# A change to a kernel

A Trainium2 kernel in raw Bass. Each change is traced through the code before it is run; then its result is given, and at the end why.

## The inputs

From the reference program:

~~~python
D_MODEL = 2048
BATCH = 1
SEQ = 256
DEPTH = 2
CHUNK = 64
N_MEM = 256
HEAD_DIM = 64
A_HEADS = 16
A_LEFT_CHUNKS = 8
A_BAND = (A_LEFT_CHUNKS + 1) * CHUNK
REL_CLIP = 128
B_HEADS = 16
B_KV_HEADS = 2
B_GROUP = B_HEADS // B_KV_HEADS
B_WINDOW = 128
B_LEFT_CHUNKS = B_WINDOW // CHUNK - 1
ROPE_THETA = 10000.0
A_W = A_HEADS * HEAD_DIM
B_QW = B_HEADS * HEAD_DIM
B_KW = B_KV_HEADS * HEAD_DIM
ATT_IN = 3 * A_W + B_QW + 2 * B_KW
ATT_OUT = A_W + B_QW
D_RNN = D_MODEL
RNN_BLOCKS = 16
RNN_BLOCK_W = D_RNN // RNN_BLOCKS
RNN_CONV = 4
LRU_C = 8.0
XA_HEADS = 4
XA_HEAD_DIM = 128
XA_W = XA_HEADS * XA_HEAD_DIM
D_FF = 5632
FFN_CONV = 3
EPS = 1e-6
N_ATT = (DEPTH + 1) // 2
N_REC = DEPTH // 2
kernel_name = "hybrid_chunked_relpos_swa_sink_rglru_convffn"
~~~

The reference program's inputs, by name, type and shape:

~~~text
x: float32 [1, 256, 2048]
mem: float32 [1, 256, 2048]
att_norm: float32 [1, 2048]
att_w_in: float32 [1, 2048, 4352]
att_a_qnorm: float32 [1, 64]
att_a_knorm: float32 [1, 64]
att_a_relbias: float32 [1, 16, 257]
att_b_qnorm: float32 [1, 64]
att_b_knorm: float32 [1, 64]
att_b_sinks: float32 [1, 16]
att_w_out: float32 [1, 2048, 2048]
rec_norm: float32 [1, 2048]
rec_w_in: float32 [1, 2048, 4096]
rec_conv_w: float32 [1, 4, 2048]
rec_conv_b: float32 [1, 2048]
rec_gate_a_w: float32 [1, 16, 128, 128]
rec_gate_a_b: float32 [1, 2048]
rec_gate_x_w: float32 [1, 16, 128, 128]
rec_gate_x_b: float32 [1, 2048]
rec_lambda: float32 [1, 2048]
rec_w_out: float32 [1, 2048, 2048]
mem_norm: float32 [2048]
xa_norm: float32 [2, 2048]
xa_wq: float32 [2, 2048, 512]
xa_wkv: float32 [2, 2048, 1024]
xa_qnorm: float32 [2, 128]
xa_knorm: float32 [2, 128]
xa_wo: float32 [2, 512, 2048]
ffn_norm: float32 [2, 2048]
ffn_w_up: float32 [2, 2048, 11264]
ffn_conv_w: float32 [2, 3, 11264]
ffn_conv_b: float32 [2, 11264]
ffn_w_down: float32 [2, 5632, 2048]
~~~

## The kernel

This version passes the check below. Parts that the changes do not touch are left out, as marked.

~~~python
import concourse.bass as bass
from concourse import mybir
from contextlib import ExitStack
import numpy as np
P = 128
D_MODEL, SEQ, N_MEM = 2048, 256, 256
KT = D_MODEL // P
TT = SEQ // P
CHUNK, HEAD_DIM = 64, 64
A_HEADS, B_HEADS, B_KV_HEADS, REL_CLIP = 16, 16, 2, 128
XA_HEADS, XA_DIM = 4, 128
XA_W = XA_HEADS * XA_DIM
A_W = A_HEADS * HEAD_DIM
D_FF = 5632
FT = D_FF // P
# ... lines 16 to 18 left out
SLOTS = 4
UE = 1024
COLS = 512
NEG = -1e30
SQ = 32
TOK_DOWN = FT // 2
X_TURNS = {8: (0, 0), 9: (0, 1), 10: (1, 0), 11: (1, 1)}
U_FULL = KT // 2
# ... lines 27 to 41 left out
HALO, RUN = 4, 4 + CHUNK
UP_ITER = FT // 4
MOVES = 16 * 16
FIRST_UNITS = [(b, u) for u in range(U_FULL - 2) for b in range(2)] + [(b, u) for b in range(2) for u in (U_FULL - 2, U_FULL - 1)]
FIRST_SQUARES = {1: (0,), 2: (1,), 3: (2, 3), 4: (4,), 5: (5, 6), 6: (7,)}
FIRST_ADDS = {5: ((0, 2, 2),), 7: ((4, 6, 2),), 8: ((0, 4, 2),), 9: ((0, 1, 1),)}
MEM_SUMS = {1: (0,), 2: (1, 2), 3: (3,)}
# ... lines 49 to 62 stand in the diff
        self.sem, self.n, self.i, self.per, self.at = sem, 0, None, 0, 0
# ... lines 64 to 69 left out
    def link(self, eng, ins):
        self.need(eng, self.mark(ins))
    def enter(self, i, per):
        self.i, self.per, self.at = i, per, self.n
# ... lines 74 to 76 left out
def trunk(nc, t):
    F, R = mybir.dt.float32, mybir.dt.float32r
    ALU, ACT, X = mybir.AluOpType, mybir.ActivationFunctionType, mybir.AxisListType.X
    ctx = ExitStack()
    with ctx:
        top = [(nc.sbuf_base + 63) // 64 * 64]
        def at(name, offset, shape, dt=F):
            return nc.alloc_sbuf_tensor_at(name, [P] + shape, dt, offset=offset)
        def size(shape):
            n = 4
            for s in shape:
                n *= s
            return (n + 31) // 32 * 32
# ... lines 90 to 93 left out
        def sem(name):
            return ctx.enter_context(nc.semaphore(name))
        XT = top[0]
        xT = sb("xT", [KT, SEQ])
        XG = top[0]
        xg_hl = sb("xg_hl", [KT, 2, SEQ], R)
        xg_hi, xg_lo = xg_hl[:, :, 0, :], xg_hl[:, :, 1, :]
        raw = sb("raw", [SLOTS, UE])
# ... lines 102 to 105 left out
        a_hi, a_lo = a_hl[:, :, 0, :], a_hl[:, :, 1, :]
# ... lines 107 to 110 left out
        FFN = top[0]
        UT, ZT = FFN, FFN + size([4, 4, RUN])
        u_t = sb("u_t", [4, 4, RUN])
        z_t = sb("z_t", [4, 4, RUN])
        y_up = at("y_up", UT, [TT, COLS])
# ... lines 116 to 122 left out
        u_sum = at("u_sum", top[0], [COLS])
# ... lines 124 to 128 left out
        fconv = sb("fconv", [FT * 2 * 4])
# ... lines 130 to 183 left out
        g_rec = at("g_rec", R2 + 8192, [4, SEQ])
# ... lines 185 to 196 stand in the diff
        raw_full = [sem(f"raw_full{s}") for s in range(SLOTS)]
        hi_done, lo_done, pe_unit = sem("hi_done"), sem("lo_done"), sem("pe_unit")
# ... lines 199 to 202 left out
        gate_w_in, fconv_in = sem("gate_w_in"), sem("fconv_in")
# ... lines 204 to 215 left out
        proj_free = sem("proj_free")
# ... lines 217 to 220 left out
        tap_done, mid_done, conv_done, gelu_done = sem("tap_done"), sem("mid_done"), sem("conv_done"), sem("gelu_done")
        g_ready, g_hi, g_lo = sem("g_ready"), sem("g_hi"), sem("g_lo")
# ... lines 223 to 227 left out
        ry_ready, ry_hi, ry_lo = sem("ry_ready"), sem("ry_hi"), sem("ry_lo")
# ... lines 229 to 242 stand in the diff
                        ("rec", N_REC), ("out1", N_OUT), ("xq1", N_XQ), ("xo1", N_XO), ("up1", N_UP), ("down1", N_DOWN)):
            first[name] = c + (EXTRA if name in AFTER else 0)
# ... lines 245 to 264 stand in the diff
                    if x[0] == "t":
# ... lines 266 to 288 stand in the diff
        for name, k in (("out0", N_BLOCKS), ("xo0", N_BLOCKS), ("down0", 4), ("rec", 16), ("out1", N_BLOCKS),
                        ("xo1", N_BLOCKS), ("down1", N_BLOCKS)):
            fblock[name] = n
# ... lines 292 to 327 left out
        def split_lo(dve, c, i=None, per=0):
            s = c % SLOTS
            dve.wait_ge(hi_done, times(c + 1, i, per))
            nc.vector.tensor_tensor(w_lo[:, s, :], raw[:, s, :], w_hi[:, s, :].bitcast(F),
                                    ALU.subtract).then_inc(lo_done, 1)
        def paired_hi(act, e):
# ... lines 334 to 344 stand in the diff
            act.wait_ge(pe_unit, e - SLOTS + 1)
            nc.scalar.activation(w_hi[:, s, cols], src, ACT.Copy).then_inc(hi_done, 1)
        def paired_lo(dve, e):
# ... lines 348 to 354 stand in the diff
            nc.vector.tensor_tensor(w_lo[:, s, cols], src, w_hi[:, s, cols].bitcast(F), ALU.subtract).then_inc(lo_done, 1)
        def feature_unit(pe, c, k0, nk, hi, lo, bank, start, stop, middle=None):
# ... lines 357 to 366 left out
        def pair_part(pe, c, k0, ks, x, bank, start, stop, i=None, per=0, ready=None, done=True):
# ... lines 368 to 384 left out
        def pair_unit(pe, c, k0, x, bank, start, stop, i=None, per=0, ready=None):
            pair_part(pe, c, k0, range(4), x, bank, start, stop, i, per, ready)
        def sum_part(pe, c, ks, x, bank, ready, done=True):
# ... lines 388 to 398 left out
        def token_unit(pe, c, k0, nk, hi, lo, bank, start, stop, ready=None, bank_free=None, i=None, per=0):
            s, n = c % SLOTS, UE // nk
            if c == 0:
                pe.wait_ge(hi_half, 1)
            else:
                pe.wait_ge(hi_done, times(c + 1, i, per))
            for k in range(nk):
                if ready:
                    ready(k0 + k)
                if c == 0 and k == 1:
                    pe.wait_ge(hi_done, 1)
                for tt in range(TT):
                    if bank_free and k == 0:
                        bank_free(tt)
                    for q, a in enumerate((hi, lo)):
                        nc.tensor.matmul(ps[:, bank + tt, 0:n], a[:, k0 + k, tt * P:tt * P + P], w_hi[:, s, k * n:k * n + n],
                                         start=start and k == 0 and q == 0, stop=False)
            pe.wait_ge(lo_done, times(c + 1, i, per))
            for k in range(nk):
                for tt in range(TT):
                    last = nc.tensor.matmul(ps[:, bank + tt, 0:n], hi[:, k0 + k, tt * P:tt * P + P], w_lo[:, s, k * n:k * n + n],
                                            start=False, stop=stop and k == nk - 1)
            last.then_inc(pe_unit, 1)
# ... lines 422 to 472 left out
        def _(sp):
# ... lines 474 to 502 left out
            def units(c0, c1, before=0):
                with sp.Fori(c0 // SLOTS, c1 // SLOTS) as i:
                    for s in range(SLOTS):
                        sp.wait_ge(lo_done, i * SLOTS + (s + 1 - SLOTS + before))
# ... lines 507 to 536 stand in the diff
            sp.wait_ge(xsq_ready, SQ_BEFORE["xo1"] + N_BLOCKS)
            for b in range(4):
                if b:
                    units(x_moved + (b - 1) * SLOTS, x_moved + b * SLOTS, EXTRA)
                for a in range(4):
# ... lines 542 to 548 stand in the diff
                    sp.dma_start(t["out_t"][n, tt, :, :], x_tok[:, n, tt, :]).then_inc(out_done, 16)
            sp.wait_ge(out_done, 16 * 4 * TT)
# ... lines 551 to 567 left out
        def column(buf, index, i=None, per=0):
            if i is None or isinstance(i, int):
                index = times(index, i, per)
# ... lines 571 to 575 left out
        AFTER = {"out0": XA0, "xo0": FFN0, "out1": XA1, "xo1": FFN1}
        UNITS = {"out0": U_BLOCK, "out1": U_BLOCK, "xo0": U_XA_OUT, "xo1": U_XA_OUT}
# ... lines 578 to 591 left out
        def _(pe):
# ... lines 593 to 668 left out
            def values(g):
                pe.wait_ge(pT_act, g + 1)
                if g == 4:
                    pe.wait_ge(bv2_ready, 1)
                for j in range(4):
                    o, pair = 3 * head_of(j) * P, 2 * g + j // 2
                    for kt in range(TT):
                        val = v[:, kt, pair * P:(pair + 1) * P] if g < 4 else bv2[:, kt, (g - 4) // 2, :, :].rearrange("p e d -> p (e d)")
                        last = nc.tensor.matmul(ps[:, 4 + j % 2, (j // 2) * SEQ + kt * P:(j // 2 + 1) * SEQ], val,
                                                probsT[:, o + 2 * kt * P:o + (2 + kt) * P],
                                                start=kt == 0, stop=kt == 1, skip_group_check=True)
                last.then_inc(o_ps, 1)
# ... lines 681 to 820 left out
            def product(e, cols, form, bank, start, stop, low):
# ... lines 822 to 824 left out
                    return nc.tensor.matmul(ps[:, bank, :], x_hi, w_lo[:, s, cols], start=False, stop=stop)
# ... lines 826 to 832 stand in the diff
                    return a_hi[:, 2 * u + k, tok], a_lo[:, 2 * u + k, tok]
# ... lines 834 to 843 stand in the diff
# ... lines 844 to 846 left out
                for x, products in enumerate(work):
# ... lines 848 to 851 left out
                    for cols, form, bank in products:
                        done = product(e + x, cols, form, bank, False, end and bank >= 4, True)
# ... lines 854 to 875 stand in the diff
                for tt in range(TT):
                    tok = slice(tt * P, (tt + 1) * P)
# ... lines 878 to 882 left out
            def down_section():
                def value_there(k):
                    if k % 4 == 0:
# ... lines 886 to 895 stand in the diff
                    for tt in range(TT):
                        o = (f % 2) * SEQ + tt * P
                        last = nc.tensor.transpose(ps[:, 4 + f // 2, o:o + P], y_up[:, tt, f * P:(f + 1) * P], ident[:, :])
# ... lines 899 to 944 left out
        def _(act):
# ... lines 946 to 1222 left out
            def rec_step(i, u):
# ... lines 1224 to 1256 left out
                    A(flat(g_rec[:, :, :]), flat(g_rec[:, :, :]), ACT.Gelu_apprx_tanh).then_inc(gp_ready, 1)
# ... lines 1258 to 1274 stand in the diff
                    scaled_hi(k, REC, xg_h)
            def down_section():
# ... lines 1277 to 1288 stand in the diff
                        split_hi(act, e)
# ... lines 1290 to 1297 stand in the diff
                c0 = first["rec"]
# ... lines 1299 to 1337 left out
        def _(dve):
# ... lines 1339 to 1696 left out
            def x_turn(tt, half):
                ks = slice(half * KT // 2, (half + 1) * KT // 2)
                V.transpose(x_turned[:, :, tt, ks, :].rearrange("p a k j -> p k a j"),
                            xT[:, ks, tt * P:(tt + 1) * P].rearrange("p k (a i) -> p k a i", a=4)).then_inc(xz_ready, 1)
            def tile_adds(n):
                for tt in range(TT):
# ... lines 1703 to 1714 stand in the diff
                V.tensor_tensor(s4, a12, s2, ALU.add).then_inc(form_made, 1)
# ... lines 1716 to 1743 stand in the diff
                if part == 1:
                    ch.link(dve, V.tensor_tensor(u_sum[:, :], u_sum[:, :], ps[:, 7, :], ALU.add))
                    V.tensor_tensor(x_tok[:, n0, 1, :], x_tok[:, n0, 1, :], u_sum[:, :], ALU.add)
                    ch.link(dve, V.tensor_tensor(x_tok[:, n1, 1, :], x_tok[:, n1, 1, :], u_sum[:, :], ALU.subtract))
                if part == 2:
                    x = x_tok[:, n1, :, :]
                    ins = V.tensor_tensor(x, x, ps[:, 5, :].unsqueeze(1).to_broadcast([P, TT, COLS]), ALU.add)
                    ins.then_inc(sum_done, 1)
                    dve.wait_ge(sum_done, q + 1)
            def last_section():
                c0 = first["down1"]
                for e in range(c0 + SLOTS, END + SLOTS):
# ... lines 1756 to 1762 stand in the diff
                        dve.wait_ge(pe_unit, done + 1)
# ... lines 1764 to 1775 left out
            def rec_block(i, q):
# ... lines 1777 to 1779 left out
                part = 2 * (q % 2)
# ... lines 1781 to 1795 left out
            def rec_scan(i, u):
# ... lines 1797 to 1816 left out
                if u == 13:
                    dve.wait_ge(ry_hi, times(1, i, 1))
                    V.tensor_tensor(pair_tiles(a_lo, 0, 4, i, 4), u_rec[:, :, :], pair_tiles(a_hi, 0, 4, i, 4).bitcast(F),
                                    ALU.subtract).then_inc(ry_lo, 1)
            def rec_work(i, u):
                if u in (0, 4, 8) or (u == 12 and not isinstance(i, int)):
                    rec_block(i, u // U_BLOCK + 1)
# ... lines 1824 to 1853 stand in the diff
                    x = xT[:, 4 * n + k, :].rearrange("p (c i) -> p c i", i=SQ)
                    last = V.tensor_tensor(x, x, u_dn[:, :, :, k, :].rearrange("p t a i -> p (t a) i"), ALU.add)
                last.then_inc(proj_free, 1)
# ... lines 1857 to 1860 left out
            def x_lo(tiles):
                dve.wait_ge(proj_free, fblock["down0"] + 2 + tiles[0] // 4 + 1)
# ... lines 1863 to 1865 left out
            def down_section():
# ... lines 1867 to 1878 stand in the diff
                        paired_lo(dve, e)
# ... lines 1880 to 1886 left out
                    for j in range(2):
                        if now - j in TURNED_HI:
                            k = 4 * TURNED_HI[now - j] + 2 * j
# ... lines 1890 to 1895 stand in the diff
# ... lines 1896 to 1927 left out
        def _(pool):
# ... lines 1929 to 1976 left out
            def out_section(name):
# ... lines 1978 to 1980 left out
                with pool.Fori(0, N_BLOCKS // 2) as i:
                    ch.enter(i, 2)
                    for q in range(2):
# ... lines 1984 to 1986 left out
                        if n in (FFN0, FFN1):
                            total, squares = by_tile_order(total), [by_chunk(x) for x in squares]
# ... lines 1989 to 2000 left out
            def halos(l):
# ... lines 2002 to 2008 left out
                def halo(i, half):
                    pool.wait_ge(ut_in, times(MOVES * (2 * l * UP_ITER + half + 1), i, 2 * MOVES))
                    one = ones[:, 0:24].rearrange("p (a k n) -> p a k n", a=3, k=4)
                    G.tensor_tensor(u_t[:, 1:4, :, HALO - 2:HALO], u_t[:, 0:3, :, RUN - 2:RUN], one, ALU.mult).then_inc(halo_done, 1)
                with pool.Fori(0, UP_ITER) as i:
                    for half in range(2):
# ... lines 2015 to 2049 stand in the diff
                pool.dma_start(gate_w[:, :, :, :], src).then_inc(gate_w_in, 16)
# ... lines 2051 to 2053 left out
            out_section("out0")
# ... lines 2055 to 2062 stand in the diff
            gate_inputs(None)
# ... lines 2064 to 2072 left out
def _stream(inp):
# ... lines 2074 to 2080 left out
    def pairs(w, n, swap=False):
# ... lines 2082 to 2089 left out
    parts = [qk[[U_FULL * b + u for b, u in FIRST_UNITS]], qk[len(FIRST_UNITS):], blocks(w_in[:, 4 * A_W:], 4, 2 * P),
             blocks(w_in[:, 3 * A_W:4 * A_W], 2, COLS), blocks(w_in[:, 2 * A_W:3 * A_W], 2, COLS),
             blocks(a["xa_wkv"][0], 2, COLS), blocks(a["xa_wkv"][1], 2, COLS), blocks(a["att_w_out"][0], 4, 2 * P)]
    for l in range(2):
# ... lines 2094 to 2100 left out
        woven = np.stack([(xo if kind == "x" else up)[j] for kind, j in WOVEN])
        parts += [xq, woven, up[len(WOVEN) - N_XO:]]
# ... lines 2103 to 2111 stand in the diff
def _by_tile(v):
    v = v.reshape(-1, v.shape[-1] // P, P)
    return v.transpose(2, 1, 0)
def _arrays(inp):
# ... lines 2116 to 2132 left out
    order = np.array([0, 2, 1, 3])
# ... lines 2134 to 2164 left out
~~~

## The check

Each version is built for the chip and then run in the instruction-level simulator with its race detector on. The run must end, and the outputs must be finite and agree with the reference within bounds. A version can fail by a data race, a semaphore race, a deadlock, NaN or inf, wrong values, a read of memory that it has not written, or a refusal by the build. The simulator fills memory that was never written with NaN and refuses most reads of bytes that still belong to an earlier tile.

## Change 1, to the kernel above

~~~diff
--- before.py
+++ after.py
@@ -49,14 +49,18 @@
 XO_BANK = (0, 4, 2, 6, 0, 2, 0, 2)
 UP_BANK = (4, 6)
 PAIR_ORDER = \
-    [[("c", u) for u in range(6, 12)] + [x for j in range(4) for x in (("s", j), ("c", 12 + 2 * j), ("c", 13 + 2 * j))]
-     + [("s", 4), ("c", 20), ("s", 5), ("c", 21)],
-     [("c", u) for u in range(6, 12)] + [x for j in range(4) for x in (("s", j), ("c", 12 + 2 * j), ("c", 13 + 2 * j))]
-     + [("s", 4), ("c", 20), ("s", 5), ("c", 21)],
-     [("c", u) for u in range(6, 9)] + [x for j in range(6) for x in (("s", j), ("c", 9 + 2 * j), ("c", 10 + 2 * j))] + [("c", 21)]]
-PAIRS = [sum(kind == "s" for kind, _ in order) for order in PAIR_ORDER]
-LAYER_FORMS = [PAIRS[0], max(PAIRS[1:])]
-FORMS_AT = [[0, 2, 14], [0, 2, 14, 40][:LAYER_FORMS[1] // 2]]
+    [[("c", u) for u in range(5, 11)] + [x for j in range(4) for x in (("s", j), ("c", 11 + 2 * j), ("c", 12 + 2 * j))]
+     + [("s", 4), ("c", 19), ("c", 20), ("c", 21)],
+     [("a", u) for u in range(5, 16)] + [("c", 16)] + [x for j in range(5) for x in ((j % 2 and "d" or "s", j), ("c", 17 + j))]
+     + [("b", u) for u in range(5, 16)],
+     [("c", u) for u in range(7, 13)] + [x for j in range(6) for x in ((j % 2 and "d" or "s", j), ("c", 13 + j))]
+     + [("c", 19), ("d", 6), ("c", 20), ("c", 21)],
+     [("c", u) for u in range(8, 11)] + [x for j in range(8) for x in ((j % 2 and "d" or "s", j), ("c", 11 + j))] + [("c", u) for u in range(19, 22)]]
+PAIRS = [sum(kind in "sd" for kind, _ in order) for order in PAIR_ORDER]
+LAYER_PAIRS = [PAIRS[0] + PAIRS[1], PAIRS[2] + PAIRS[3]]
+LAYER_FORMS = [max(PAIRS[:2]), max(PAIRS[2:])]
+FORM_BATCHES = [(n + 1) // 2 for n in LAYER_FORMS]
+FORMS_AT = [[0, 2, 14], [0, 2, 14, 38]]
 XQ_ORDER = [(0, 0), (1, 0), (0, 1), (2, 0), (1, 1), (3, 0), (2, 1), (3, 1)]
 class Chain:
     def __init__(self, sem):
@@ -185,12 +189,13 @@
         gate_w = at("gate_w", R2 + 12288, [2, 4, P])
         x_turned = at("x_turned", AR + size([FT - 9, 2, SEQ]), [4, TT, KT, SQ])
         x_tok = at("x_tok", XT, [4, TT, COLS])
-        t_in = [at("t_in0", XG + size([PAIRS[0], 4, 2, P]), [2, UE]), at("t_in1", FFN + 2 * size([4, 4, RUN]), [2, UE])]
-        t_raw = at("t_raw", ZT, [UE])
+        t_in = [at("t_in0", XG + 24576, [2, UE]), at("t_in1", FFN + 2 * size([4, 4, RUN]), [2, UE])]
+        t_raw = [at("t_raw0", XG + size([LAYER_FORMS[0], 4, 2, P]), [UE]), at("t_raw1", ZT, [UE])]
+        assert size([LAYER_FORMS[0], 4, 2, P]) + 4 * UE <= 24576
         s_f = [at(f"s_f{l}", XG, [LAYER_FORMS[l], 4, 2, P]) for l in range(2)]
         s_hl = [at(f"s_hl{l}", XG, [LAYER_FORMS[l], 4, 2, P], R) for l in range(2)]
-        dn_sum = at("dn_sum", XG + size([PAIRS[0] - 1, 4, 2, P]), [COLS])
-        y_dn = at("y_dn", XG + size([PAIRS[0], 4, 2, P]), [TT, COLS])
+        y_part = at("y_part", XG + 24576, [TT, COLS])
+        dn_sum = [u_sum, at("dn_sum", XG + 24576 + 4096, [COLS])]
         a_f = [s_f[l][:, :, :, :, :].rearrange("p a (k t) h n -> p (a k) t h n", t=TT) for l in range(2)]
         cross = at("cross", AR + size([FT - 1, 2, SEQ]), [2, SEQ])
         ps = ctx.enter_context(nc.psum_tensor("ps", [P, 8, COLS], F))
@@ -229,14 +234,15 @@
         sp_exp, sp_done = sem("sp_exp"), sem("sp_done")
         xz_ready, x_tok_in, tile_ps, tile_done = sem("xz_ready"), sem("x_tok_in"), sem("tile_ps"), sem("tile_done")
         dn_out, dz_ready, du_in, dt_ps = sem("dn_out"), sem("dz_ready"), sem("du_in"), sem("dt_ps")
+        part_ready = sem("part_ready")
         out_done = sem("out_done")
         form_made, form_hi, form_lo = sem("form_made"), sem("form_hi"), sem("form_lo")
         t_loaded = [sem(f"t_loaded{s}") for s in range(2)]
         t_added = [sem(f"t_added{s}") for s in range(2)]
-        wsum_ready, p1_out, sum_done = sem("wsum_ready"), sem("p1_out"), sem("sum_done")
+        wsum_ready, third_ready, p1_out, sum_done = sem("wsum_ready"), sem("third_ready"), sem("p1_out"), sem("sum_done")
         chains = {n: Chain(sem(f"{n}_self")) for n in ("act", "dve", "pool")}
-        EXTRA, AFTER = 2 * PAIRS[0], ("rec", "out1", "xq1", "xo1", "up1", "down1")
-        assert EXTRA % SLOTS == 0 and PAIRS[0] % 2 == 0
+        EXTRA, AFTER = 2 * LAYER_PAIRS[0], ("rec", "out1", "xq1", "xo1", "up1", "down1")
+        assert EXTRA % SLOTS == 0
         first = {}
         c = 0
         for name, n in (("tok", N_TOK), ("mem", N_MEMP), ("out0", N_OUT), ("xq0", N_XQ), ("xo0", N_XO), ("up0", N_UP), ("down0", N_DOWN),
@@ -245,20 +251,25 @@
             assert c % SLOTS == 0
             c += n
         N_UNITS = c
-        GROUPS, SPLIT, RAW_OF, WSUM_SPLIT, SPLIT_OF, SUM_BEFORE = [], {}, {}, {}, {}, {}
+        GROUPS, SPLIT, RAW_OF, WSUM_SPLIT, SPLIT_OF, SUM_BEFORE, ADDING = [], {}, {}, {}, {}, {}, []
+        GROUP_FROM, HALF = [], set()
         n = 0
         for g, order in enumerate(PAIR_ORDER):
-            if g < 2:
-                e = first["down0"] if g == 0 else first["down1"]
+            if g % 2 == 0:
+                e = first["down1" if g else "down0"]
                 c = e - (EXTRA if g else 0)
+            GROUP_FROM.append(e)
             steps = []
             for kind, u in order:
                 steps.append((kind, u, e, n))
-                parts = [("w", c), ("w", c + 1)]
-                if kind == "s":
+                parts = [("w", c)] if kind in "ab" else [("w", c), ("w", c + 1)]
+                if kind in "sd":
                     parts = [("w", c), ("h", c + 1), ("t", n, 0), ("t", n, 1)]
                     RAW_OF[n] = c
                     SUM_BEFORE[e] = n
+                    ADDING.append(2 if kind == "s" else 1)
+                    if kind == "s":
+                        HALF.add(c + 1)
                     n += 1
                 for j, x in enumerate(parts):
                     SPLIT[e + j] = x
@@ -266,23 +277,29 @@
                         WSUM_SPLIT[x[1], x[2]] = e + j
                     else:
                         SPLIT_OF[x[1]] = e + j
-                e, c = e + len(parts), c + 2
-            if g == 0:
-                PAIR_END = e
-                for j in range(2 * TOK_DOWN):
-                    SPLIT[e + j] = ("w", c + j)
-                    SPLIT_OF[c + j] = e + j
-                assert e + 2 * TOK_DOWN == first["rec"]
+                c += 1 if kind in "ab" else 2
+                e += len(parts)
             GROUPS.append(steps)
+            if g == 1:
+                assert e == first["rec"]
         assert c == N_UNITS
         END = e
+        PAIR_END = GROUP_FROM[1]
         STEP0 = [sum(PAIRS[:g]) for g in range(len(PAIRS))]
         LAST_STEP = [STEP0[g] + PAIRS[g] - 1 for g in range(len(PAIRS))]
-        ADDS_AT = {e + b + SLOTS: (2 * q + b, e + b) for q in range(2) for _, u, e, _ in GROUPS[1 + q] if u == TOK_DOWN - 1 for b in range(2)}
-        SUMS_FROM = [max(e for e, x in ADDS_AT.items() if x[0] == 1) + 1, WSUM_SPLIT[LAST_STEP[2], 1] + SLOTS]
-        TURN_AT = {PAIR_END - 2: 0, PAIR_END + 8: 1, PAIR_END + TOK_DOWN - 1: 2}
-        ADD_AT = {PAIR_END + 7: 0, PAIR_END + 15: 1, PAIR_END + TOK_DOWN + 7: 2}
-        TURNED_HI = {at_unit + 1: n for at_unit, n in ADD_AT.items()}
+        LAST_SPLIT = [WSUM_SPLIT[n, 1] for n in LAST_STEP]
+        FIRST_OF = [[min(u for kind, u, _, _ in steps if kind in ("c", "ab"[b])) for b in range(2)] for steps in GROUPS]
+        LAST_OF = [[max(e + b * (kind == "c") for kind, u, e, _ in steps if kind in ("c", "ab"[b])) for b in range(2)] for steps in GROUPS]
+        def adds_until(n):
+            return 16 * sum(ADDING[m] for m in range(n % 2, n + 1, 2))
+        def thirds_until(n):
+            return ADDING[:n + 1].count(1)
+        ADDS_AT = {LAST_OF[2 + q][b] + SLOTS: (2 * q + b, LAST_OF[2 + q][b]) for q in range(2) for b in range(2)}
+        SUMS_FROM = [max(e for e, x in ADDS_AT.items() if x[0] == 1) + 1, LAST_SPLIT[3] + SLOTS]
+        TAIL = max(e for kind, _, e, _ in GROUPS[1] if kind == "c") + 2
+        TURN_AT = {PAIR_END - 2: 0, PAIR_END + 8: 1, TAIL: 2}
+        ADD_AT = {PAIR_END + 7: 0, PAIR_END + 15: 1, TAIL + 7: 2}
+        TURNED_HI = {TAIL + 2: 0, TAIL + 4: 1, TAIL + 8: 2}
         SUMS_AT = {SUMS_FROM[q] + j: (q, j) for q in range(2) for j in range(3)}
         fblock = {}
         n = 0
@@ -334,11 +351,13 @@
             s, x, l = e % SLOTS, SPLIT[e], int(e >= first["rec"])
             cols = slice(COLS if x[0] == "h" else 0, UE)
             if x[0] == "t" and x[2] == 0:
-                act.wait_ge(t_added[x[1] % 2], 32 * (x[1] // 2 + 1))
+                act.wait_ge(t_added[x[1] % 2], adds_until(x[1]))
+                if ADDING[x[1]] == 1:
+                    act.wait_ge(third_ready, thirds_until(x[1]))
                 src = t_in[l][:, x[1] % 2, :]
             elif x[0] == "t":
                 act.wait_ge(wsum_ready, 2 * x[1] + 2)
-                src = t_raw[:, :]
+                src = t_raw[l][:, :]
             else:
                 act.wait_ge(raw_full[x[1] % SLOTS], 16 * (x[1] // SLOTS + 1))
                 src = raw[:, x[1] % SLOTS, cols]
@@ -348,7 +367,7 @@
             s, x, l = e % SLOTS, SPLIT[e], int(e >= first["rec"])
             cols = slice(COLS if x[0] == "h" else 0, UE)
             if x[0] == "t":
-                src = t_raw[:, :] if x[2] else t_in[l][:, x[1] % 2, :]
+                src = t_raw[l][:, :] if x[2] else t_in[l][:, x[1] % 2, :]
             else:
                 src = raw[:, x[1] % SLOTS, cols]
             dve.wait_ge(hi_done, e + 1)
@@ -507,30 +526,33 @@
                         unit(s, i * SLOTS + s)
             def sums_first(n, l):
                 c, z = RAW_OF[n], n % 2
-                if n >= STEP0[l] + 2:
+                if n >= STEP0[2 * l] + 2:
                     sp.wait_ge(lo_done, WSUM_SPLIT[n - 2, 0] + 1)
                     sp.wait_ge(wsum_ready, 2 * (n - 2) + 1)
                 sp.dma_start(t_in[l][:, z, 0:COLS], t["w_stream"][c, :, 0:COLS]).then_inc(t_loaded[z], 16)
-                sp.dma_start(t_in[l][:, z, COLS:UE], t["w_stream"][c + 1, :, COLS:UE]).then_inc(t_loaded[z], 16)
+                if ADDING[n] == 2:
+                    sp.dma_start(t_in[l][:, z, COLS:UE], t["w_stream"][c + 1, :, COLS:UE]).then_inc(t_loaded[z], 16)
             def down_units(l, c0, c1, steps):
-                for n in steps[:2]:
-                    sums_first(n, l)
                 for c in range(c0, c1):
                     old = c - SLOTS
+                    if c == c0 + (0 if l else 8):
+                        if l == 0:
+                            sp.wait_ge(pe_unit, first["down0"])
+                        for n in steps[:2]:
+                            sums_first(n, l)
                     sp.wait_ge(lo_done, SPLIT_OF.get(old, old + (EXTRA if l else 0)) + 1)
                     for n in steps:
                         if old in (RAW_OF[n], RAW_OF[n] + 1):
                             sp.wait_ge(wsum_ready, 2 * n + 2)
                         if c == RAW_OF[n] + 6 and n + 2 in steps:
                             sums_first(n + 2, l)
-                    if c - 1 in RAW_OF.values():
+                    if c in HALF:
                         sp.dma_start(raw[:, c % SLOTS, COLS:UE], t["w_stream"][c, :, COLS:UE]).then_inc(raw_full[c % SLOTS], 16)
                     else:
                         unit(c % SLOTS, c)
             units(4 * SLOTS, first["down0"])
-            sp.wait_ge(pe_unit, first["down0"])
             rec0 = first["rec"] - EXTRA
-            down_units(0, first["down0"], rec0 + SLOTS, list(range(PAIRS[0])))
+            down_units(0, first["down0"], rec0 + SLOTS, list(range(LAYER_PAIRS[0])))
             x_moved = first["up1"] - EXTRA + 6 * SLOTS
             units(rec0 + SLOTS, x_moved, EXTRA)
             sp.wait_ge(xz_ready, len(X_TURNS))
@@ -542,7 +564,7 @@
                     sp.dma_start(x_tok[SQ * a:SQ * a + SQ, b, :, :].rearrange("p t n -> p (t n)"),
                                  x_turned[SQ * b:SQ * b + SQ, a, :, :, :].rearrange("p t k j -> p (t k j)")).then_inc(x_tok_in, 16)
             units(x_moved + 3 * SLOTS, first["down1"] - EXTRA, EXTRA)
-            down_units(1, first["down1"] - EXTRA, N_UNITS, list(range(STEP0[1], len(RAW_OF))))
+            down_units(1, first["down1"] - EXTRA, N_UNITS, list(range(LAYER_PAIRS[0], len(RAW_OF))))
             for n in range(4):
                 for tt in range(TT):
                     sp.wait_ge(tile_done, TT * n + tt + 1)
@@ -826,7 +848,7 @@
                 nc.tensor.matmul(ps[:, bank, :], x_hi, w_hi[:, s, cols], start=start, stop=False)
                 return nc.tensor.matmul(ps[:, bank, :], x_lo, w_hi[:, s, cols], start=False, stop=False)
             def paired(g, u, e, n):
-                l, begin, end = int(g > 0), n == STEP0[g], n == LAST_STEP[g]
+                l, begin, end = g // 2, n == STEP0[g], n == LAST_STEP[g]
                 first_cols, second_cols = slice(0, COLS), slice(COLS, UE)
                 def a_part(k, tt):
                     tok = slice(tt * P, (tt + 1) * P)
@@ -834,10 +856,12 @@
                 def s_part(f):
                     return s_hl[l][:, u, f, 0, :], s_hl[l][:, u, f, 1, :]
                 if u % 2 == 0:
-                    pe.wait_ge(form_lo, (LAYER_FORMS[0] // 2 if l else 0) + u // 2 + 1)
+                    pe.wait_ge(form_lo, l * FORM_BATCHES[0] + u // 2 + 1)
                 if begin:
-                    if g == 2:
+                    if g == 3:
                         pe.wait_ge(sum_done, 1)
+                    elif g == 1:
+                        pe.wait_ge(dn_out, TT * 2)
                     else:
                         pe.wait_ge(up_out, TT * 2 * UP_ITER * (l + 1))
                 work = (((first_cols, a_part(0, 0), 4), (second_cols, a_part(1, 0), 0)),
@@ -854,22 +878,23 @@
                     done.then_inc(pe_unit, 1)
             def block_pair(g, value_there=None, freed=None):
                 for kind, u, e, n in GROUPS[g]:
-                    if kind == "s":
+                    if kind in "sd":
                         paired(g, u, e, n)
                         continue
-                    begin, end = u == PAIRS[g], u == TOK_DOWN - 1
-                    for b in range(2):
-                        if g == 2 and b and end:
+                    for b in (0, 1) if kind == "c" else (0,) if kind == "a" else (1,):
+                        at_unit = e + (b if kind == "c" else 0)
+                        begin, end = u == FIRST_OF[g][b], at_unit == LAST_OF[g][b]
+                        if g == 3 and b and end:
                             continue
-                        token_unit(pe, e + b, 2 * u, 2, a_hi, a_lo, 2 * b, begin, end, value_there if b == 0 else None,
+                        token_unit(pe, at_unit, 2 * u, 2, a_hi, a_lo, 2 * b, begin, end, value_there if b == 0 else None,
                                    (lambda tt, b=b: freed(2 * b + tt)) if freed and begin else None)
             def last_section():
                 def value_there(k):
                     if k % 4 == 0:
                         pe.wait_ge(g_lo, UP_ITER + k // 4 + 1)
                 pe.wait_ge(proj_free, fblock["down1"] + 2)
-                block_pair(1, value_there)
-                block_pair(2, None, lambda tile: pe.wait_ge(tile_done, tile + 1))
+                block_pair(2, value_there)
+                block_pair(3, None, lambda tile: pe.wait_ge(tile_done, tile + 1))
                 c = END - 1
                 s, k0 = c % SLOTS, FT - 2
                 pe.wait_ge(lo_done, c + 1)
@@ -886,10 +911,7 @@
                         pe.wait_ge(g_lo, k // 4 + 1)
                 pe.wait_ge(proj_free, fblock["down0"] + 2)
                 block_pair(0, value_there)
-                for n in (2, 3):
-                    pe.wait_ge(dn_out, TT * (n - 1))
-                    for u in range(TOK_DOWN):
-                        token_unit(pe, PAIR_END + TOK_DOWN * (n - 2) + u, 2 * u, 2, a_hi, a_lo, 2 * (n % 2), u == 0, u == TOK_DOWN - 1)
+                block_pair(1, None, lambda tile: pe.wait_ge(dn_out, tile + 1))
             def turn_last():
                 pe.wait_ge(dn_out, TT * 4)
                 for f in range(4):
@@ -1258,17 +1280,13 @@
                 if u == 13:
                     act.wait_ge(ry_ready, times(1, i, 1))
                     A(pair_tiles(a_hi, 0, 4, i, 4), u_rec[:, :, :], ACT.Copy).then_inc(ry_hi, 1)
-            def down_tiles(n):
-                act.wait_ge(pe_unit, PAIR_END + TOK_DOWN * (n - 1))
-                act.wait_ge(proj_free, fblock["down0"] + 2 + n)
-                for tt in range(TT):
-                    A(y_up[:, tt, :], ps[:, 2 * (n % 2) + tt, :], ACT.Copy).then_inc(dn_out, 1)
             def form_splits(l, pos):
-                if pos - 1 in FORMS_AT[l]:
-                    b = FORMS_AT[l].index(pos - 1)
-                    act.wait_ge(form_made, (LAYER_FORMS[0] // 2 if l else 0) + b + 1)
-                    A(s_hl[l][:, 2 * b:2 * b + 2, :, 0, :].rearrange("p a f n -> p (a f) n"),
-                      s_f[l][:, 2 * b:2 * b + 2, :, 1, :].rearrange("p a f n -> p (a f) n"), ACT.Copy).then_inc(form_hi, 1)
+                if pos - 3 in FORMS_AT[l]:
+                    b = FORMS_AT[l].index(pos - 3)
+                    pairs = slice(2 * b, min(2 * b + 2, LAYER_FORMS[l]))
+                    act.wait_ge(form_made, l * FORM_BATCHES[0] + b + 1)
+                    A(s_hl[l][:, pairs, :, 0, :].rearrange("p a f n -> p (a f) n"),
+                      s_f[l][:, pairs, :, 1, :].rearrange("p a f n -> p (a f) n"), ACT.Copy).then_inc(form_hi, 1)
             def x_hi(n):
                 act.wait_ge(proj_free, fblock["down0"] + 2 + n + 1)
                 for k in range(4 * n, 4 * n + 4):
@@ -1277,12 +1295,13 @@
                 for e in range(first["down0"] + SLOTS, first["rec"] + SLOTS):
                     now = e - SLOTS
                     pos = now - first["down0"]
-                    if now == WSUM_SPLIT[LAST_STEP[0], 1]:
-                        act.wait_ge(conv_done, 8 * UP_ITER)
+                    if now in LAST_SPLIT[:2]:
+                        if now == LAST_SPLIT[0]:
+                            act.wait_ge(conv_done, 8 * UP_ITER)
+                        else:
+                            act.wait_ge(proj_free, fblock["down0"] + 2 + 2)
                         act.wait_ge(pe_unit, now + 1)
                         A(y_up[:, 0, :], ps[:, 4, :], ACT.Copy).then_inc(p1_out, 1)
-                    if now == first["rec"] - 1:
-                        down_tiles(3)
                     if e < first["rec"]:
                         paired_hi(act, e)
                     else:
@@ -1290,8 +1309,6 @@
                     if pos < 10:
                         value_slot(0, UP_ITER, pos)
                     form_splits(0, pos)
-                    if now == PAIR_END + TOK_DOWN - 1:
-                        down_tiles(2)
                     if now in TURNED_HI:
                         x_hi(TURNED_HI[now])
             def rec_section():
@@ -1703,12 +1720,13 @@
                     x = x_tok[:, n, tt, :]
                     V.tensor_tensor(x, x, ps[:, 2 * (n % 2) + tt, :], ALU.add).then_inc(tile_done, 1)
             def forms(l, b):
-                f = s_f[l]
-                ch.link(dve, V.tensor_tensor(a_f[l][:, 4 * b:4 * b + 4, :, 0, :],
-                                             a_hi[:, 4 * b:4 * b + 4, :].rearrange("p k (t n) -> p k t n", t=TT).bitcast(F),
-                                             a_lo[:, 4 * b:4 * b + 4, :].rearrange("p k (t n) -> p k t n", t=TT).bitcast(F), ALU.add))
-                a11, a21, a12, a22 = (f[:, 2 * b:2 * b + 2, j, 0, :] for j in range(4))
-                s1, s2, s3, s4 = (f[:, 2 * b:2 * b + 2, j, 1, :] for j in range(4))
+                f, pairs = s_f[l], slice(2 * b, min(2 * b + 2, LAYER_FORMS[l]))
+                ks = slice(2 * pairs.start, 2 * pairs.stop)
+                ch.link(dve, V.tensor_tensor(a_f[l][:, ks, :, 0, :],
+                                             a_hi[:, ks, :].rearrange("p k (t n) -> p k t n", t=TT).bitcast(F),
+                                             a_lo[:, ks, :].rearrange("p k (t n) -> p k t n", t=TT).bitcast(F), ALU.add))
+                a11, a21, a12, a22 = (f[:, pairs, j, 0, :] for j in range(4))
+                s1, s2, s3, s4 = (f[:, pairs, j, 1, :] for j in range(4))
                 ch.link(dve, V.tensor_tensor(s1, a21, a22, ALU.subtract))
                 ch.link(dve, V.tensor_tensor(s2, s1, a11, ALU.subtract))
                 V.tensor_tensor(s3, a11, a21, ALU.subtract)
@@ -1716,28 +1734,33 @@
             def form_work(l, pos):
                 if pos in FORMS_AT[l]:
                     forms(l, FORMS_AT[l].index(pos))
-                if pos - 1 in FORMS_AT[l]:
-                    b = FORMS_AT[l].index(pos - 1)
-                    dve.wait_ge(form_hi, (LAYER_FORMS[0] // 2 if l else 0) + b + 1)
-                    V.tensor_tensor(s_hl[l][:, 2 * b:2 * b + 2, :, 1, :].rearrange("p a f n -> p (a f) n"),
-                                    s_f[l][:, 2 * b:2 * b + 2, :, 1, :].rearrange("p a f n -> p (a f) n"),
-                                    s_hl[l][:, 2 * b:2 * b + 2, :, 0, :].rearrange("p a f n -> p (a f) n").bitcast(F), ALU.subtract).then_inc(form_lo, 1)
+                if pos - 4 in FORMS_AT[l]:
+                    b = FORMS_AT[l].index(pos - 4)
+                    pairs = slice(2 * b, min(2 * b + 2, LAYER_FORMS[l]))
+                    dve.wait_ge(form_hi, l * FORM_BATCHES[0] + b + 1)
+                    V.tensor_tensor(s_hl[l][:, pairs, :, 1, :].rearrange("p a f n -> p (a f) n"),
+                                    s_f[l][:, pairs, :, 1, :].rearrange("p a f n -> p (a f) n"),
+                                    s_hl[l][:, pairs, :, 0, :].rearrange("p a f n -> p (a f) n").bitcast(F), ALU.subtract).then_inc(form_lo, 1)
             def weight_sums(n):
-                c, z = RAW_OF[n], n % 2
+                c, z, l = RAW_OF[n], n % 2, int(n >= LAYER_PAIRS[0])
                 b21, b22 = (raw[:, x % SLOTS, COLS:UE] for x in (c, c + 1))
-                t1, t2, t4 = t_in[int(n >= PAIRS[0])][:, z, 0:COLS], t_raw[:, 0:COLS], t_raw[:, COLS:UE]
+                t1, t3, t2, t4 = t_in[l][:, z, 0:COLS], t_in[l][:, z, COLS:UE], t_raw[l][:, 0:COLS], t_raw[l][:, COLS:UE]
                 for x in (c, c + 1):
                     dve.wait_ge(raw_full[x % SLOTS], 16 * (x // SLOTS + 1))
-                dve.wait_ge(t_added[z], 32 * (n // 2 + 1))
                 if n:
                     dve.wait_ge(lo_done, WSUM_SPLIT[n - 1, 1] + 1)
+                if ADDING[n] == 1:
+                    if l == 0:
+                        dve.wait_ge(pe_unit, first["down0"])
+                    V.tensor_tensor(t3, raw[:, (c + 1) % SLOTS, 0:COLS], b22, ALU.add).then_inc(third_ready, 1)
+                dve.wait_ge(t_added[z], adds_until(n))
                 V.tensor_tensor(t2, t1, b22, ALU.add).then_inc(wsum_ready, 1)
                 dve.wait_ge(wsum_ready, 2 * n + 1)
                 V.tensor_tensor(t4, t2, b21, ALU.add).then_inc(wsum_ready, 1)
             def product_sums(q, part):
                 n0, n1 = 2 * q, 2 * q + 1
                 if part == 0:
-                    dve.wait_ge(p1_out, q + 2)
+                    dve.wait_ge(p1_out, q + 3)
                     ch.link(dve, V.tensor_tensor(x_tok[:, n0, 0, :], x_tok[:, n0, 0, :], u_sum[:, :], ALU.add))
                     ch.link(dve, V.tensor_tensor(u_sum[:, :], u_sum[:, :], ps[:, 6, :], ALU.add))
                     ch.link(dve, V.tensor_tensor(x_tok[:, n1, 0, :], x_tok[:, n1, 0, :], u_sum[:, :], ALU.subtract))
@@ -1756,7 +1779,7 @@
                     pos = e - SLOTS - c0
                     if e in SUMS_AT:
                         q, part = SUMS_AT[e]
-                        dve.wait_ge(pe_unit, WSUM_SPLIT[LAST_STEP[1 + q], 1] + 1)
+                        dve.wait_ge(pe_unit, LAST_SPLIT[2 + q] + 1)
                         product_sums(q, part)
                     if e in ADDS_AT and ADDS_AT[e][0] < 3:
                         n, done = ADDS_AT[e]
@@ -1824,30 +1847,33 @@
                 if u in (0, 1, 2):
                     rec_taps(i, 2 - u)
                 rec_scan(i, u)
-            def pair_sums(part):
-                if part == 0:
-                    dve.wait_ge(p1_out, 1)
-                    ch.link(dve, V.tensor_tensor(dn_sum[:, :], y_up[:, 0, :], ps[:, 6, :], ALU.add))
-                    ch.link(dve, V.tensor_tensor(dn_sum[:, :], dn_sum[:, :], ps[:, 7, :], ALU.add))
-                if part == 1:
-                    V.tensor_tensor(y_up[:, 0, :], y_up[:, 0, :], ps[:, 0, :], ALU.add).then_inc(dn_out, 1)
-                    V.tensor_tensor(y_up[:, 1, :], dn_sum[:, :], ps[:, 1, :], ALU.add).then_inc(dn_out, 1)
-                if part == 2:
-                    V.tensor_tensor(y_dn[:, 0, :], ps[:, 2, :], dn_sum[:, :], ALU.subtract)
-                    ch.link(dve, V.tensor_tensor(y_dn[:, 1, :], ps[:, 3, :], dn_sum[:, :], ALU.subtract))
-                    ch.link(dve, V.tensor_tensor(y_dn[:, 0, :], y_dn[:, 0, :], ps[:, 7, :], ALU.add))
-                    for tt in range(TT):
-                        V.tensor_tensor(y_dn[:, tt, :], y_dn[:, tt, :], ps[:, 5, :], ALU.add).then_inc(dn_out, 1)
+            def pair_sums(g):
+                total = dn_sum[g]
+                dve.wait_ge(p1_out, g + 1)
+                ch.link(dve, V.tensor_tensor(total[:, :], y_up[:, 0, :], ps[:, 6, :], ALU.add))
+                ch.link(dve, V.tensor_tensor(total[:, :], total[:, :], ps[:, 7, :], ALU.add))
+            def first_block(g):
+                V.tensor_tensor(y_up[:, 0, :], y_up[:, 0, :], ps[:, 0, :], ALU.add).then_inc(dn_out, 1)
+                V.tensor_tensor(y_up[:, 1, :], dn_sum[g][:, :], ps[:, 1, :], ALU.add).then_inc(dn_out, 1)
+            def second_block():
+                V.tensor_tensor(y_up[:, 0, :], ps[:, 2, :], dn_sum[0][:, :], ALU.subtract)
+                ch.link(dve, V.tensor_tensor(y_up[:, 1, :], ps[:, 3, :], dn_sum[0][:, :], ALU.subtract))
+                ch.link(dve, V.tensor_tensor(y_up[:, 0, :], y_up[:, 0, :], ps[:, 7, :], ALU.add))
+                for tt in range(TT):
+                    V.tensor_tensor(y_up[:, tt, :], y_up[:, tt, :], ps[:, 5, :], ALU.add).then_inc(dn_out, 1)
+            def last_parts():
+                ch.link(dve, V.tensor_tensor(y_part[:, 0, :], ps[:, 7, :], dn_sum[1][:, :], ALU.subtract))
+                V.tensor_tensor(y_part[:, 0, :], y_part[:, 0, :], ps[:, 5, :], ALU.add).then_inc(part_ready, 1)
+                V.tensor_tensor(y_part[:, 1, :], ps[:, 5, :], dn_sum[1][:, :], ALU.subtract).then_inc(part_ready, 1)
             def down_turn(n):
                 if n:
                     dve.wait_ge(du_in, MOVES * n)
                 else:
                     dve.wait_ge(ut_in, 2 * UP_ITER * MOVES)
-                y = y_dn if n == 1 else y_up
                 for tt in range(TT):
                     dve.wait_ge(dn_out, TT * n + tt + 1)
                     V.transpose(z_dn[:, :, tt, :, :].rearrange("p b k i -> p b (k i)"),
-                                y[:, tt, :].rearrange("p (b m) -> p b m", b=4)).then_inc(dz_ready, 1)
+                                y_up[:, tt, :].rearrange("p (b m) -> p b m", b=4)).then_inc(dz_ready, 1)
             def x_add(n):
                 dve.wait_ge(du_in, MOVES * (n + 1))
                 for k in range(4):
@@ -1867,12 +1893,21 @@
                 for e in range(first["down0"] + SLOTS, first["rec"] + SLOTS):
                     now = e - SLOTS
                     pos = now - first["down0"]
-                    for part, done in enumerate((WSUM_SPLIT[LAST_STEP[0], 1], PAIR_END - 2, PAIR_END - 1)):
-                        if now == done:
-                            dve.wait_ge(pe_unit, done + 1)
-                            pair_sums(part)
+                    for g in range(2):
+                        if now == LAST_SPLIT[g]:
+                            dve.wait_ge(pe_unit, now + 1)
+                            pair_sums(g)
+                            if g:
+                                last_parts()
+                        if now == LAST_OF[g][0]:
+                            dve.wait_ge(pe_unit, now + 1)
+                            first_block(g)
                     if now in ADD_AT:
                         x_add(ADD_AT[now])
+                    if now in TURN_AT and TURN_AT[now] == 1:
+                        dve.wait_ge(pe_unit, PAIR_END)
+                        dve.wait_ge(proj_free, fblock["down0"] + 2 + 1)
+                        second_block()
                     if e in SUM_BEFORE:
                         weight_sums(SUM_BEFORE[e])
                     if e < first["rec"]:
@@ -1890,6 +1925,10 @@
                             x_lo((k, k + 1))
             def rec_section():
                 c0 = first["rec"]
+                dve.wait_ge(pe_unit, c0)
+                for tt in range(TT):
+                    dve.wait_ge(part_ready, tt + 1)
+                    V.tensor_tensor(y_up[:, tt, :], y_part[:, tt, :], ps[:, 2 + tt, :], ALU.add).then_inc(dn_out, 1)
                 for u in range(U_FULL):
                     if u == 0:
                         x_add_turned()
@@ -2015,35 +2054,44 @@
                         moves(i, half)
                         halo(i, half)
             def added(n):
-                z, x = n % 2, t_in[int(n >= PAIRS[0])]
-                pool.wait_ge(t_loaded[z], 32 * (n // 2 + 1))
-                for h in range(2):
+                z, x = n % 2, t_in[int(n >= LAYER_PAIRS[0])]
+                pool.wait_ge(t_loaded[z], adds_until(n))
+                for h in range(ADDING[n]):
                     pool.dma_start(x[:, z, h * COLS:(h + 1) * COLS], t["w_stream"][RAW_OF[n] + 1, :, 0:COLS],
                                    accum_op=ALU.add).then_inc(t_added[z], 16)
             def down_section():
-                for n in range(PAIRS[0]):
+                for n in range(2):
+                    added(n)
+                pool.wait_ge(g_lo, UP_ITER)
+                pool.dma_start(fconv[:, :], t["fconv1"]).then_inc(fconv_in, 16)
+                for n in range(2, PAIRS[0] + 1):
                     added(n)
                 pool.wait_ge(ssq_ps, REC)
                 ch.link(pool, G.memset(acc[:, :], 0.0))
                 def move(n):
                     pool.wait_ge(dz_ready, TT * (n + 1))
-                    if n == 1:
-                        pool.wait_ge(proj_free, fblock["down0"] + 2 + n)
+                    pool.wait_ge(dn_out, TT * (n + 1))
                     for b in range(4):
                         for a in range(4):
                             pool.dma_start(u_dn[SQ * b:SQ * b + SQ, :, a, :, :].rearrange("p t k i -> p t (k i)"),
                                            z_dn[SQ * a:SQ * a + SQ, b, :, :, :].rearrange("p t k i -> p t (k i)")).then_inc(du_in, 16)
-                move(0)
-                move(1)
-                for n in range(4):
-                    if n == 2:
-                        move(n)
+                def squares(n):
                     pool.wait_ge(proj_free, fblock["down0"] + 2 + n + 1)
                     sum_squares(pool, xT, range(4 * n, 4 * n + 4))
+                move(0)
+                added(PAIRS[0] + 1)
+                move(1)
+                squares(0)
+                for n in range(PAIRS[0] + 2, LAYER_PAIRS[0]):
+                    added(n)
+                squares(1)
+                move(2)
+                squares(2)
+                squares(3)
                 G.engine_nop().then_inc(acc_ready, 1)
                 stats_pool(pool, REC)
             def last_section():
-                for n in range(STEP0[1], len(RAW_OF)):
+                for n in range(LAYER_PAIRS[0], len(RAW_OF)):
                     added(n)
             def gate_load(i):
                 src = t["gate_w"][:, 0, :, :, :] if i is None else t["gate_w"][:, bass.ds(i, 1), :, :, :].rearrange("p q w m n -> p (q w) m n")
@@ -2055,8 +2103,6 @@
             cross_attention(0)
             out_section("xo0")
             halos(0)
-            pool.wait_ge(g_lo, UP_ITER)
-            pool.dma_start(fconv[:, :], t["fconv1"]).then_inc(fconv_in, 16)
             down_section()
             pool.wait_ge(pe_unit, first["rec"])
             gate_load(None)
@@ -2103,9 +2149,8 @@
         down = a["ffn_w_down"][l]
         down = by_squares(down) if l else np.concatenate([in_runs(down[:, :3 * COLS]), down[:, 3 * COLS:]], 1)
         down = blocks(down, 2, COLS)
-        units = [TOK_DOWN * (2 * q + b) + u for q in range(1 + l) for _, u in PAIR_ORDER[l + q] for b in range(2)]
-        down = down[units + list(range(len(units), len(down)))]
-        parts += [down]
+        sides = {"a": (0,), "b": (1,)}
+        parts += [down[[TOK_DOWN * (2 * q + b) + u for q in range(2) for kind, u in PAIR_ORDER[2 * l + q] for b in sides.get(kind, (0, 1))]]]
     return np.ascontiguousarray(np.concatenate(parts, 0))
 def _feature_major(x):
     return np.ascontiguousarray(x.T.reshape(-1, P, x.shape[0]).transpose(1, 0, 2))
~~~

### Trace

1. Hunks in diff order, without judgement.
 - `PAIR_ORDER`: now four groups, with new kinds "a" and "b" (one block only) and "d" (a step with one DMA add). New `LAYER_PAIRS`, `FORM_BATCHES`; `FORMS_AT` changes.
 - Buffers: `t_in0` is now written as XG+24576, `t_raw` is split per layer, `y_part` is new, `dn_sum` becomes a list.
 - Semaphores: `part_ready`, `third_ready`; `EXTRA` changes.
 - Schedule tables: `ADDING`, `HALF`, `FIRST_OF`, `LAST_OF`, `TAIL`, `TURN_AT`, `ADD_AT`, `TURNED_HI`.
 - `paired_hi`/`paired_lo`: the source is `t_raw[l]`; the waits of `paired_hi` use `adds_until` and `thirds_until`.
 - SP: `sums_first`, `down_units`.
 - PE: `paired`, `block_pair`, and group 1 in place of the loop over blocks 2 and 3.
 - ACT: `down_tiles` removed, `form_splits` later, `y_up` copy for two groups.
 - DVE: forms, `weight_sums`, `pair_sums`, `first_block`, `second_block`, `last_parts`, rec start.
 - Pool: `added`, `fconv` load moved, squares interleaved.
 - Host: stream order for both layers.

2. Counts. Steps per group: 5, 5, 7, 8. So `LAYER_PAIRS` = [10, 15], `EXTRA` = 20 (a multiple of 4), `LAYER_FORMS` = [5, 8], `FORM_BATCHES` = [3, 4]. Layer 0 uses three entries of `FORMS_AT[0]`, the last with one pair through `min(...)`. Each layer 0 group covers u = 5..21 conventionally in both blocks and u = 0..4 by steps.

3. Space in XG. The 5 forms take 5·4·2·128·4 = 20480 bytes; `t_raw0` adds 4096, giving 24576, as asserted. `t_in0` takes 8192 more, ending at 32768, the size of `xg_hl` (16·2·256·4). `y_part` lies on slot 0 of `t_in0`, and `dn_sum[1]` on slot 1. They are written only after `pe_unit` reaches `LAST_SPLIT[1]` + 1, when steps 8 and 9 are consumed. The buffers fit.

4. Can the t semaphores be met by the wrong increments? `adds_until(n)` adds 16 per DMA over steps of n's parity: n=0 gives 32. SP issues `1 + (ADDING == 2)` loads and Pool `range(ADDING[n])` adds, so loads and adds match. Step n+2 loads only after `wsum_ready` 2n+1, which follows the `t_added` wait of step n. No later increment can stand in for an earlier one.

5. Can Pool's moved `g_lo` wait block DVE? Pool serves `added(0)` and `added(1)` first. Step 0 starts at offset 12, so `weight_sums(0)` runs at pos 8; step 1 starts at offset 20, so its call is at pos 16, beyond `pos < 10` of the value work. Step 2 is later still, hence no cycle here.

6. Is the "d" operand right? For "d", c+1 is not in `HALF`, so SP loads the whole unit. `V.tensor_tensor(t3, raw[:, (c + 1) % SLOTS, 0:COLS], b22, ALU.add)` equals the DMA form, c+1's second half plus its first. ACT waits on `thirds_until`. The operands are all SBUF and the XG bytes are guarded by `pe_unit >= first["down0"]`.

7. `u_sum` as `dn_sum[0]`: what else lives there in layer 0 stands in omitted lines, so nothing is concluded.

8. Group 0 in `block_pair`. `FIRST_OF[0]` is 5 for both blocks, and the first conventional unit executed is ("c", 5). It spans 12 + 4·8 + 4 + 6 = 58 − 4 units: 12 + 32 + 4 + 6 = 54. Both banks 0/1 and 2/3 start there.

9. Group 1 by hand. The order gives a5..a15 at `PAIR_END`+0..+10, c16 at +11 (b=0) and +12 (b=1), s0 at +13..+16, c17, d1, and so on to c21; only then b5..b15. `FIRST_OF[1][0]` is the minimum u over kinds "c" and "a": 5, executed first. `FIRST_OF[1][1]` is the minimum over "c" and "b": also 5. But block 1 first executes c16, not b5. Does `begin` hold for c16 with b=1? `begin, end = u == FIRST_OF[g][b], ...` gives 16 == 5, false.

10. First consequence: `(lambda tt, b=b: freed(2 * b + tt)) if freed and begin else None` yields None at +12. The waits `dn_out >= 3` and `dn_out >= 4`, which protect banks 2 and 3, are not taken there. They are taken at b5, far too late.

11. Who still needs banks 2 and 3? `second_block` reads `ps[:, 2, :]` and `ps[:, 3, :]` for group 0, and DVE runs it when `TURN_AT[now] == 1`, at now = `PAIR_END`+8. Is that ordered before PE's unit +12 by another route? `token_unit` starts its high matmuls after `hi_done`; `lo_done` is awaited only after them. ACT's `paired_hi(+12)` needs `raw_full` and `pe_unit` +9; SP's reload of that raw slot needs the low split four stream units back, at +8. None depends on `second_block`.

12. PE's previous unit, +11, needs `lo_done` for +11, which DVE gives at now = +7, before `second_block`. The `dn_out >= TT * 2` wait in `paired` comes at +13, after unit +12 in program order. The lo matmuls of +12 would follow the read if `paired_lo(+12)` does, but the high ones need not. So PE writes banks 2 and 3 while DVE may read them. The Trainium skill's PSUM page says that a TensorE write and a VectorE read on the same bank and quadrant at once are a collision that the hardware neither stalls nor arbitrates, so a semaphore must separate them.

13. Timing does not rescue it: after the same `lo_done`, PE has only four low matmuls of 512 columns before bank 2, while DVE has two 512-column PSUM reads, the second from bank 3.

14. Second consequence: c16 block 1 runs with `start=False` on group 0's sums, and b5 later runs with `start=True`. By the same skill page, the first-matmul flag clears the written bits of the bank and overwrites. All of c16..c21 for block 1 and the paired products in those banks are lost. `rec_section` then adds `ps[:, 2 + tt, :]` without them, so the values are wrong even without the overlap.

15. Remaining places. Groups 0, 2 and 3 execute their minimum u first, so they start correctly. `paired` in group 1 waits for all four tiles before banks 4..7. In the rec start, `y_part` is read after `part_ready`, before the final `dn_out`.

16. Weighing: the unordered write at `PAIR_END`+12 against `second_block`'s reads is met before the lost sums at b5 can reach an output. The forecast is a data race on PSUM banks 2 and 3, with wrong values behind it.

Verdict before the run: it fails with a data race (chance of passing: 4 in 100).

### Result

The version failed with a data race.

~~~text
PsumBankConflict: PSUM bank conflict (core 0): PE WRITE(ps) and the earlier DVE READ(ps) both use PSUM bank 2, partitions 0-31, and nothing orders them: the earlier instruction is DVE instruction #961 and engine PE is only synchronized with DVE instructions through #960.
Prior Instruction I-14202 : DVE TensorTensor wait:S[proj_free]>=19 out=[dt.float32@y_up_58_set:[[1024, 128], [1, 512]]] in=[dt.float32@ps_set+1024:[[4096, 128], [1, 512]], dt.float32@u_sum_69_set:[[512, 128], [1, 512]]] op=AluOpType.subtract 
Current Instruction I-4954 :  PE Matmult wait:S[hi_done]>=391 out=[dt.float32@ps_set+1024:[[4096, 128], [1, 512]]] in=[dt.float32r@w_hi_52_set+2048:[[4096, 128], [1, 512]], dt.float32r@a_hl_54_set+16384:[[22528, 128], [1, 128]]] start_tensor_calc=False stop_tensor_calc=False tile_size=(128, 128) tile_position=(0, 0) 
~~~

## Trying a fix

Steps 9 to 13 found this. PE I-4954, waiting only for `hi_done` 391, is c16's block 1 product into bank 2; DVE I-14202 is the bank 2 minus `u_sum` subtraction of `second_block`. `FIRST_OF` must name the first executed unit, restoring both the `freed` waits and `start`.

~~~diff
--- before.py
+++ after.py
@@ -289,5 +289,5 @@
         LAST_STEP = [STEP0[g] + PAIRS[g] - 1 for g in range(len(PAIRS))]
         LAST_SPLIT = [WSUM_SPLIT[n, 1] for n in LAST_STEP]
-        FIRST_OF = [[min(u for kind, u, _, _ in steps if kind in ("c", "ab"[b])) for b in range(2)] for steps in GROUPS]
+        FIRST_OF = [[min(e + b * (kind == "c") for kind, u, e, _ in steps if kind in ("c", "ab"[b])) for b in range(2)] for steps in GROUPS]
         LAST_OF = [[max(e + b * (kind == "c") for kind, u, e, _ in steps if kind in ("c", "ab"[b])) for b in range(2)] for steps in GROUPS]
         def adds_until(n):
@@ -884,5 +884,5 @@
                     for b in (0, 1) if kind == "c" else (0,) if kind == "a" else (1,):
                         at_unit = e + (b if kind == "c" else 0)
-                        begin, end = u == FIRST_OF[g][b], at_unit == LAST_OF[g][b]
+                        begin, end = at_unit == FIRST_OF[g][b], at_unit == LAST_OF[g][b]
                         if g == 3 and b and end:
                             continue
~~~

Group 1, block 1 now begins at `PAIR_END` + 12, after `dn_out` reaches 3 and 4, and b5 accumulates instead of clearing banks 2 and 3. The other groups keep their first units. The new wait closes no printed cycle: `second_block` runs at offset 8 and needs only earlier PE units and the first `x_add`. Left-out readers of `u_sum` or of the moved buffers could still hide a second fault. Chance of passing: 80 in 100.

The patched version passed the check.

The run confirms that the two lines order unit +12 after `second_block` and that the outputs agree with the reference; the patched version was not run on a chip. It cures the fault: the `dn_out` waits come back and `start` moves to c16. It keeps all of the change and gives up only the racing overlap. No printed group needs the same mend, and the left-out lines named in the forecast showed no second fault.

## Why change 1 failed

The rule that decides the case is in the message: the two engines' uses of one PSUM bank and the same partitions must be ordered. The first kernel held `pe.wait_ge(dn_out, TT * (n - 1))` ahead of these banks; the change removed it.

A chip would be harmed: the Trainium skill's PSUM page states that a TensorE write and a VectorE read on one bank and quadrant at once raise an error and can return wrong data. By its accumulation rule, the late `start` at b5 would also discard sums (not run).

The trace in hindsight. The forecast of the trace was right. Step 9 decided it: `FIRST_OF[1][1]` is 5 while block 1 first runs c16. Steps 10 to 12 hold as well, and they name the pair that the message reports. Step 7 left open what else uses `u_sum`, since the lines are left out; the patched version keeps `dn_sum = [u_sum, ...]`, so the check found nothing there. Step 14's "paired products in those banks" rests on left-out lines of `paired`. Its second fault, `start` at b5, is absent from the patched version, where the same line puts `start` at c16; no run showed it alone.

To carry over. When a change reorders the units of an accumulation group, check that the unit flagged as first is the first one issued into each PSUM bank, because in this code both the clearing flag and the wait that frees the bank hang on it.
